# A change to a kernel

A Trainium2 kernel in Tile. Each change is traced through the code before it is run; then its result is given, and at the end why.

## The inputs

From the reference program:

~~~python
D_MODEL = 1024
BATCH = 1
SEQ = 128
DEPTH = 2
DEC_BATCH = 1
DEC_SEQ = 512
PAST_LEN = 128
GRID_W = 64
ATTN_BLOCK = 128
WINDOW = 128
SGU_CHUNK = 128
RET_CHUNK = 128
HEAD_DIM = 64
GROUP_WIDTH = D_MODEL // 4
A_HEADS = GROUP_WIDTH // HEAD_DIM
A_KV_HEADS = A_HEADS // 2
A_GROUP = A_HEADS // A_KV_HEADS
B_HEADS = 4
B_HEAD_DIM = GROUP_WIDTH // B_HEADS
C_HEADS = 4
C_HEAD_DIM = GROUP_WIDTH // C_HEADS
D_GROUPS = 4
D_GROUP_DIM = GROUP_WIDTH // D_GROUPS
POOL_WINDOWS = (2, 4, 8, 16)
D_FF = 2816
CONV_W = 3
ROPE_BASE = 10000.0
LN_EPS = 1e-5
NEG_INF = -1e30
SPLIT_SIZES = (GROUP_WIDTH, A_KV_HEADS * HEAD_DIM, A_KV_HEADS * HEAD_DIM,
               GROUP_WIDTH, GROUP_WIDTH,
               GROUP_WIDTH, GROUP_WIDTH, GROUP_WIDTH, GROUP_WIDTH, GROUP_WIDTH,
               GROUP_WIDTH)
IN_WIDTH = sum(SPLIT_SIZES)
kernel_name = "hybrid_prefix_diffusion_step"
F32 = jnp.float32
_first_inputs = setup_inputs
_narrow_inputs = setup_inputs
~~~

The reference program's inputs, by name, type and shape:

~~~text
x_prompt: float32 [1, 128, 1024]
x_sample: float32 [1, 512, 1024]
cache_attn_k: float32 [1, 2, 128, 2, 64]
cache_attn_v: float32 [1, 2, 128, 2, 64]
state_ret: float32 [1, 2, 2, 4, 64, 64]
c: float32 [1, 1024]
c_ctx: float32 [1024]
w_ada: float32 [2, 1024, 6144]
b_ada: float32 [2, 6144]
w_in: float32 [2, 1024, 2560]
w_out: float32 [2, 1024, 1024]
attn_sink: float32 [2, 4]
sgu_norm_w: float32 [2, 256]
sgu_norm_b: float32 [2, 256]
sgu_ws: float32 [2, 4, 128, 128]
sgu_bs: float32 [2, 4, 128]
ret_decay: float32 [2, 2, 4]
ret_gn_w: float32 [2, 2, 256]
pool_w: float32 [2, 4, 64, 64]
pool_scale: float32 [2, 256]
ffn_up: float32 [2, 1024, 5632]
ffn_conv_w: float32 [2, 3, 5632]
ffn_conv_b: float32 [2, 5632]
ffn_down: float32 [2, 2816, 1024]
ln_w: float32 [2, 2, 1024]
ln_b: float32 [2, 2, 1024]
~~~

## The kernel

This version passes the check below. Parts that the changes do not touch are left out, as marked.

~~~python
import math
from contextlib import ExitStack
import concourse.bass as bass
import concourse.tile as tile
from concourse import mybir
from concourse._compat import with_exitstack
F32 = mybir.dt.float32
F32R = mybir.dt.float32r
AF = mybir.ActivationFunctionType
ALU = mybir.AluOpType
AX = mybir.AxisListType
P = 128
D = 1024
KD = D // P
DEPTH = 2
NLAT = 512
DFF = 2816
KF = DFF // P
HD = 64
EPS = 1e-5
ALPHA = (2.0 * DEPTH) ** 0.25
SPLITS = (256, 128, 128, 256, 256, 256, 256, 256, 256, 256, 256)
OFFS = [sum(SPLITS[:i]) for i in range(len(SPLITS))]
O_QA, O_KA, O_VA, O_UB, O_VB, O_QC, O_KC, O_VC, O_GF, O_GB, O_PD = OFFS
POOL_WINDOWS = (2, 4, 8, 16)
W = 642
NT = 5
SPLIT_COL = 386
UW = 664
C_ID, C_BD, C_MASK, C_RELF, C_TRIF, C_RELB, C_TRIB = 0, 128, 256, 768, 896, 1024, 1152
C_IQ, C_KC, C_COS, C_SIN, C_PF = 1280, 1536, 1538, 2050, 2562
C_N = 2594
def tcol(t):
    return 0 if t == 0 else 130 + (t - 1) * P
def cond_of(t):
    return 0 if t == 0 else 1
# ... lines 37 to 66 left out
        tt = np.arange(n)
# ... lines 68 to 80 left out
):
    nc = tc.nc
    V, S, G, T = nc.vector, nc.scalar, nc.gpsimd, nc.tensor
    load, side = nc.sync.dma_start, nc.gpsimd.dma_start
    NW, NU = 12, 23
    one = ctx.enter_context(tc.tile_pool(name="one", bufs=1))
    par = ctx.enter_context(tc.tile_pool(name="par", bufs=2))
    stg = ctx.enter_context(tc.tile_pool(name="stg", bufs=3))
    wp = ctx.enter_context(tc.tile_pool(name="wp", bufs=NW))
    up = ctx.enter_context(tc.tile_pool(name="up", bufs=NU))
    sm = ctx.enter_context(tc.tile_pool(name="sm", bufs=8))
    pp = ctx.enter_context(tc.tile_pool(name="pp", bufs=8, space=bass.MemoryType.PSUM))
    drm = ctx.enter_context(tc.tile_pool(name="drm", bufs=2, space=bass.MemoryType.DRAM))
    cnt = [0]
    def nm(p):
        cnt[0] += 1
        return f"{p}{cnt[0]}"
    def unit(shape, name="u"):
        u = up.tile([P, UW], F32, tag="u", name=nm(name))[:, 0:math.prod(shape[1:])]
        if len(shape) == 3:
            u = u.rearrange("p (a b) -> p a b", b=shape[2])
        elif len(shape) == 4:
            u = u.rearrange("p (a b c) -> p a b c", b=shape[2], c=shape[3])
        return u
    def small(n, name="s"):
        return sm.tile([P, n], F32, tag=f"s{n}", name=nm(name))
    def bank(n=512, name="m"):
        return pp.tile([P, 512], F32, tag="m", name=nm(name))[:, 0:n]
    ident = one.tile([P, P], F32, name="ident")
    bd = one.tile([P, P], F32, name="bd")
    epsb = one.tile([P, 1], F32, name="epsb")
    mhalf = one.tile([P, 4], F32, name="mhalf")
    zero = one.tile([P, 2 * KD], F32, name="zero")
    hh = one.tile([P, KD, W], F32R, name="hh")
    hl = one.tile([P, KD, W], F32R, name="hl")
    y8 = one.tile([P, KD, W], F32, name="y8")
    cs = one.tile([P, KD, 2], F32, name="cs")
    scT = one.tile([P, KD, 32], F32, name="scT")
    hhf = hh.bitcast(F32)
# ... lines 120 to 124 left out
        V.tensor_copy(out=h[:, :, 128:130], in_=zero.rearrange("p (k c) -> p k c", c=2))
    class Cols:
        n = 2
        def __init__(self, src, c0, regroup=False):
            self.src, self.c0, self.regroup = src, c0, regroup
        def dma(self):
            self.st = stg.tile([P, KD, 256], F32, tag="st", name=nm("st"))
            load(out=self.st, in_=self.src[:, self.c0:self.c0 + 256].rearrange("(k p) c -> p k c", p=P))
        def view(self, u):
            if self.regroup:
                v = self.st.rearrange("p k (kv g d) -> p k kv g d", kv=2, g=2)[:, :, :, u, :]
                return v, (KD, P), lambda w: w.rearrange("p k (kv d) -> p k kv d", kv=2)
            return self.st[:, :, u * P:(u + 1) * P], (KD, P), None
    class Vals(Cols):
        def view(self, u):
            return self.st[:, 4 * u:4 * u + 4, :], (4, 256), None
    class Rows:
        def __init__(self, chunks):
            self.chunks, self.n = chunks, len(chunks) // 2
        def dma(self):
            self.st = stg.tile([P, 4, 512], F32, tag="st", name=nm("st"))
            for j, pieces in enumerate(self.chunks):
                for p0, p1, ap in pieces:
                    load(out=self.st[p0:p1, j, :], in_=ap)
        def view(self, u):
            return self.st[:, 2 * u:2 * u + 2, :], (2, 512), None
    class AdaStage:
        n = 0
        def __init__(self, l, b, k):
            self.l, self.b, self.k = l, b, k
        def dma(self):
            self.st = stg.tile([P, 4, 512], F32, tag="st", name=nm("st"))
            wv = w_ada[self.l].rearrange("(p k) (j n) -> k p j n", k=KD, n=512)
            load(out=self.st, in_=wv[self.k][:, 4 * self.b:4 * self.b + 4, :])
    def split(view, shape, sub, eng):
        wh = wp.tile([P] + list(shape), F32R, tag="w", name=nm("wh"))
        wl = wp.tile([P] + list(shape), F32R, tag="w", name=nm("wl"))
        oh, of, ol = wh, wh.bitcast(F32), wl
        if sub is not None:
            oh, of, ol = sub(oh), sub(of), sub(ol)
        S.activation(out=oh, in_=view, func=AF.Copy)
        eng.tensor_tensor(out=ol, in0=view, in1=of, op=ALU.subtract)
        return wh, wl
    class Stream:
        NB = 3
        def __init__(self):
            self.stages, self.i_dma, self.i_split, self.u_split = [], 0, 0, 0
            self.ready, self.live = [], 0
            self.pool_share = self.clock = self.count = 0
        def add(self, *st):
            self.stages += st
        def start(self):
            while self.i_dma < min(self.NB, len(self.stages)):
                self._dma()
        def _dma(self):
            if self.i_dma < len(self.stages):
                st = self.stages[self.i_dma]
                st.dma()
                st.born = self.clock
                self.i_dma += 1
        def advance(self, limit=99, age=2):
            self.clock += 1
            while self.i_split < self.i_dma and limit > 0:
                st = self.stages[self.i_split]
                if isinstance(st, AdaStage):
                    if self.clock - st.born < age:
                        break
                    ada_step(st)
                    self.i_split += 1
                    self._dma()
                    limit -= 1
                    continue
                if self.live >= NW // 2:
                    break
                self.count += 1
                eng = G if self.pool_share and self.count % self.pool_share == 0 else V
                self.ready.append(split(*st.view(self.u_split), eng))
                self.live += 1
                limit -= 1
                self.u_split += 1
                if self.u_split == st.n:
                    self.i_split += 1
                    self.u_split = 0
                    self._dma()
        def take(self):
            while not self.ready:
                self.advance(1, 0)
            return self.ready.pop(0)
        def free(self, n=1, limit=99):
            self.live -= n
            self.advance(limit)
    ws = Stream()
    class Ada:
        pass
    adas = {}
    def ada_new(l):
        a = Ada()
        a.modT = par.tile([P, 4, KD, 2], F32, tag="modT", name=nm("modT"))
        a.scratch = drm.tile([2, 2, D], F32, tag="gs", name=nm("gs"))
        adas[l] = a
# ... lines 225 to 242 left out
    pending = []
    def flush(now=False):
        for p in list(pending):
            p[0] -= 1
            if now or p[0] <= 0:
                pending.remove(p)
                p[1]()
# ... lines 250 to 261 left out
    def gate_tiles(a, gate, h):
        out = []
        for cnd in range(2):
            g = unit([P, 512], name="gate")
            side(out=g, in_=a.scratch[gate, cnd, h * 512:(h + 1) * 512].partition_broadcast(P))
            out.append(g)
        return out
    def params(l):
        rows = unit([P, P], name="prow")
        side(out=rows[0:16, :], in_=ln_w[l].rearrange("a (m p) -> (a m) p", p=P))
        side(out=rows[16:32, :], in_=ln_b[l].rearrange("a (m p) -> (a m) p", p=P))
        side(out=rows[32:34, :], in_=pool_scale[l].rearrange("(m p) -> m p", p=P))
        side(out=rows[34:38, :], in_=ret_gn_w[l].rearrange("a (m p) -> (a m) p", p=P))
        cr = unit([P, 2, P], name="crow")
        side(out=cr[0:88, 0, :], in_=ffn_conv_w[l, 0:2].rearrange("t (f p) -> (t f) p", p=P))
        side(out=cr[0:44, 1, :], in_=ffn_conv_w[l, 2].rearrange("(f p) -> f p", p=P))
        side(out=cr[44:88, 1, :], in_=ffn_conv_b[l].rearrange("(f p) -> f p", p=P))
        return rows, cr
    def params2(rc):
        rows, cr = rc
        pt = bank(name="prT")
        T.transpose(pt[:, 0:38], rows[0:38, :], ident[0:38, 0:38])
        T.transpose(pt[:, 128:216], cr[0:88, 0, :], ident[0:88, 0:88])
        T.transpose(pt[:, 256:344], cr[0:88, 1, :], ident[0:88, 0:88])
        prm = par.tile([P, 38], F32, tag="prm", name=nm("prm"))
        cwT = par.tile([P, 4, 44], F32, tag="cwT", name=nm("cwT"))
        V.tensor_copy(out=prm, in_=pt[:, 0:38])
        V.tensor_copy(out=cwT[:, 0:2, :], in_=pt[:, 128:216].rearrange("p (t f) -> p t f", t=2))
        V.tensor_copy(out=cwT[:, 2:4, :], in_=pt[:, 256:344].rearrange("p (t f) -> p t f", t=2))
        return prm, cwT
    def mods(a, prm_ln, which):
        sh, sc = a.modT[:, 2 * which], a.modT[:, 2 * which + 1]
        s = par.tile([P, KD, 2], F32, tag=f"ms{which}", name=nm("ms"))
        V.tensor_scalar(out=s, in0=sc, scalar1=1.0, scalar2=None, op0=ALU.add)
        if prm_ln is None:
            return s, sh
        w, bb = prm_ln
        bcol = par.tile([P, KD, 2], F32, tag=f"mb{which}", name=nm("mb"))
        V.tensor_tensor(out=bcol, in0=s, in1=bb.unsqueeze(2).to_broadcast([P, KD, 2]), op=ALU.mult)
        V.tensor_tensor(out=bcol, in0=bcol, in1=sh, op=ALU.add)
        V.tensor_tensor(out=s, in0=s, in1=w.unsqueeze(2).to_broadcast([P, KD, 2]), op=ALU.mult)
        return s, bcol
    def rstd_of(var, name="rs"):
        v = small(1, name + "v")
        V.tensor_scalar(out=v, in0=var, scalar1=EPS, scalar2=None, op0=ALU.add)
        r = small(1, name)
        G.tensor_tensor(out=r, in0=v, in1=mhalf[:, 0:1], op=ALU.pow)
        return r
    xs = {}
    res = {}
    stats = {}
    def load_res(src, h, only=None):
        for t in range(NT) if only is None else (only,):
            x = unit([P, 512], name="xr")
            side(out=x, in_=src(t)[:, h * 512:(h + 1) * 512])
            xs[t, h] = x
    def resid(t, h, ps, gates, scaled):
        x = xs[t, h]
        tmp = unit([P, 512], name="rt")
        V.tensor_tensor(out=tmp, in0=ps, in1=gates[cond_of(t)], op=ALU.mult)
        if scaled:
            V.tensor_tensor(out=x, in0=x, in1=tmp, op=ALU.add)
        else:
            V.scalar_tensor_tensor(out=x, in0=x, scalar=ALPHA, in1=tmp, op0=ALU.mult, op1=ALU.add)
        if h == 0:
            stats[t] = sm.tile([P, 2, 6], F32, tag="bn", name=nm("bn"))
        V.bn_stats(out=stats[t][:, h, :], in_=x)
    def moments(t):
        mv = small(2, "mv")
        V.bn_aggr(out=mv, in_=stats[t])
        v = small(1, "ve")
        V.tensor_scalar(out=v, in0=mv[:, 1:2], scalar1=EPS, scalar2=None, op0=ALU.add)
        r = small(1, "r")
        G.tensor_tensor(out=r, in0=v, in1=mhalf[:, 0:1], op=ALU.pow)
        return mv, r
    def norm(t):
        mv, r = moments(t)
        neg = small(1, "neg")
        V.tensor_scalar(out=neg, in0=mv[:, 0:1], scalar1=-1.0, scalar2=None, op0=ALU.mult)
        nb = small(1, "nb")
        G.tensor_tensor(out=nb, in0=neg, in1=r, op=ALU.mult)
        rn[t] = (r, nb)
    rn = {}
    def normalize(t):
        r, nb = rn.pop(t)
        for h in range(2):
            S.activation(out=xs[t, h], in_=xs[t, h], func=AF.Identity, scale=r, bias=nb)
    def norm_out(t, lnwb, dst):
        mv, r = moments(t)
        lw, lb = lnwb
        for h in range(2):
            x = xs.pop((t, h))
            V.scalar_tensor_tensor(out=x, in0=x, scalar=mv[:, 0:1], in1=lw[h], op0=ALU.subtract, op1=ALU.mult)
            V.scalar_tensor_tensor(out=x, in0=x, scalar=r, in1=lb[h], op0=ALU.mult, op1=ALU.add)
            load(out=dst(t)[:, h * 512:(h + 1) * 512], in_=x)
    def ln_bcast(l, i):
        out = []
        for src in (ln_w, ln_b):
            hs = []
            for h in range(2):
                u = unit([P, 512], name="lnb")
                side(out=u, in_=src[l, i, h * 512:(h + 1) * 512].partition_broadcast(P))
                hs.append(u)
            out.append(hs)
        return out
    def ln_scale(lnwb):
        for hs in lnwb:
            for u in hs:
                S.activation(out=u, in_=u, func=AF.Copy, scale=ALPHA)
    def affine(t, h, lnwb, dst):
        lw, lb = lnwb
        x = xs.pop((t, h))
        G.tensor_tensor(out=x, in0=x, in1=lw[h], op=ALU.mult)
        G.tensor_tensor(out=x, in0=x, in1=lb[h], op=ALU.add)
        side(out=dst[t][:, h * 512:(h + 1) * 512], in_=x)
    def to_h(t, sb):
        s, b = sb
        c = cond_of(t)
        c0 = tcol(t)
        pts = []
        for half in range(2):
            pt = bank(name="hT")
            for q in range(4):
                T.transpose(pt[:, q * P:(q + 1) * P], xs[t, half][:, q * P:(q + 1) * P], ident)
            pts.append(pt)
        h32 = [unit([P, 4, P], name="h32") for _ in range(2)]
        for half in range(2):
            for q in range(4):
                m = 4 * half + q
                src, dst = pts[half][:, q * P:(q + 1) * P], h32[half][:, q, :]
                if half == 0:
                    V.tensor_scalar(out=dst, in0=src, scalar1=s[:, m, c:c + 1], scalar2=b[:, m, c:c + 1],
                                    op0=ALU.mult, op1=ALU.add)
                else:
                    S.activation(out=dst, in_=src, func=AF.Identity, scale=s[:, m, c:c + 1], bias=b[:, m, c:c + 1])
            if half == 0:
                S.activation(out=hh[:, 0:4, c0:c0 + P], in_=h32[0], func=AF.Copy)
        V.tensor_tensor(out=hl[:, 0:4, c0:c0 + P], in0=h32[0], in1=hhf[:, 0:4, c0:c0 + P], op=ALU.subtract)
        V.tensor_copy(out=hh[:, 4:8, c0:c0 + P], in_=h32[1])
        V.tensor_tensor(out=hl[:, 4:8, c0:c0 + P], in0=h32[1], in1=hhf[:, 4:8, c0:c0 + P], op=ALU.subtract)
    GA, GB = (0, SPLIT_COL), (SPLIT_COL, W)
    def fm_mm(u, lo, hi):
        wh, wl = u
        ps = bank(hi - lo, name="fm")
        for k in range(KD):
            T.matmul(ps, wh[:, k, :], hh[:, k, lo:hi], start=(k == 0), stop=False)
            T.matmul(ps, wl[:, k, :], hh[:, k, lo:hi], start=False, stop=False)
            T.matmul(ps, wh[:, k, :], hl[:, k, lo:hi], start=False, stop=(k == KD - 1))
        return ps
    class Mix:
        pass
    def attn_setup(m, l):
        m.mask = unit([P, 512], name="mask")
        side(out=m.mask, in_=consts[:, C_MASK:C_MASK + 512])
        m.cos = unit([P, 512], name="cos")
        side(out=m.cos, in_=consts[:, C_COS:C_COS + 512])
        m.sin = unit([P, 512], name="sin")
        side(out=m.sin, in_=consts[:, C_SIN:C_SIN + 512])
        m.sink = par.tile([P, 4], F32, tag="sink", name=nm("sink"))
        side(out=m.sink, in_=attn_sink[l].partition_broadcast(P))
        ckv = unit([P, 3, P], name="ckv")
        side(out=ckv[:, 0, :], in_=cache_k[0, l].rearrange("s k d -> s (k d)"))
        side(out=ckv[:, 1, :], in_=cache_v[0, l].rearrange("s k d -> s (k d)"))
        m.ck, m.cv, m.ckT = ckv[:, 0, :], ckv[:, 1, :], ckv[:, 2, :]
    def attn_setup2(m):
        pt = bank(P, name="ckT")
        T.transpose(pt, m.ck, ident)
        V.tensor_copy(out=m.ckT, in_=pt)
    def ret_setup(m, l):
        rt = unit([P, 512], name="reltri")
        side(out=rt, in_=consts[:, C_RELF:C_RELF + 512])
        iq = unit([P, 258], name="iq")
        side(out=iq, in_=consts[:, C_IQ:C_IQ + 258])
        dec = par.tile([P, 8], F32, tag="dec", name=nm("dec"))
        side(out=dec, in_=ret_decay[l].rearrange("a h -> (a h)").partition_broadcast(P))
        s0s = []
        for d in range(2):
            s0 = sm.tile([P, 2, HD], F32, tag="S", name=nm("S"), bufs=10)
# ... lines 440 to 443 left out
        V.tensor_scalar(out=ab, in0=dec, scalar1=-1.0, scalar2=None, op0=ALU.mult)
        V.tensor_tensor(out=ab, in0=ab, in1=dec, op=ALU.min)
        tt = small(8, "tt")
        S.activation(out=tt, in_=ab, func=AF.Exp)
        yield
        q = small(8, "q")
        V.tensor_scalar(out=q, in0=tt, scalar1=2.0, scalar2=None, op0=ALU.add)
        V.reciprocal(out=q, in_=q)
        V.tensor_tensor(out=q, in0=q, in1=tt, op=ALU.mult)
        z = small(8, "z")
        V.tensor_tensor(out=z, in0=q, in1=q, op=ALU.mult)
        acc = small(8, "acc")
        V.tensor_scalar(out=acc, in0=z, scalar1=1.0 / 17, scalar2=1.0 / 15, op0=ALU.mult, op1=ALU.add)
# ... lines 457 to 459 left out
        V.scalar_tensor_tensor(out=acc, in0=acc, scalar=2.0, in1=q, op0=ALU.mult, op1=ALU.mult)
        lgb = par.tile([P, 8], F32, tag="lgb", name=nm("lgb"))
        V.tensor_scalar(out=lgb, in0=dec, scalar1=0.0, scalar2=None, op0=ALU.min)
        V.tensor_tensor(out=lgb, in0=lgb, in1=acc, op=ALU.subtract)
        lgp = par.tile([P, 4], F32, tag="lgp", name=nm("lgp"))
        lv = lgb.rearrange("p (m a) -> p m a", a=2)
        V.tensor_copy(out=lgp[0:64, :], in_=lv[0:64, :, 0])
        V.tensor_copy(out=lgp[64:128, :], in_=lv[64:128, :, 1])
        m.st = [{}, {}]
# ... lines 469 to 492 left out
        m.cd = par.tile([P, 4], F32, tag="cd", name=nm("cd"))
        S.activation(out=m.cd, in_=lgp, func=AF.Exp, scale=float(P))
        m.kd = par.tile([P, 8], F32, tag="kd", name=nm("kd"))
# ... lines 496 to 498 left out
        V.tensor_scalar(out=m.kd, in0=m.kd, scalar1=0.125, scalar2=None, op0=ALU.mult)
    def sgu_setup(m, l):
        w = unit([P, 4, P], name="ws")
        side(out=w, in_=sgu_ws[l].rearrange("h i j -> i h j"))
# ... lines 503 to 506 left out
        side(out=m.nwb[:, 0, :], in_=sgu_nw[l].partition_broadcast(P))
        side(out=m.nwb[:, 1, :], in_=sgu_nb[l].partition_broadcast(P))
# ... lines 509 to 513 left out
        S.activation(out=m.wsT, in_=pt.rearrange("p (h i) -> p h i", h=4), func=AF.Copy)
    def pool_setup(m, l):
        m.pw = par.tile([P, 2, HD], F32, tag="pw", name=nm("pw"))
        side(out=m.pw, in_=pool_w[l].rearrange("(t a) c d -> (a c) t d", a=2))
        m.pf = par.tile([P, 2, 2, 8], F32, tag="pf", name=nm("pf"))
        side(out=m.pf, in_=consts[:, C_PF:C_PF + 32].rearrange("p (t e c) -> p t e c", t=2, e=2))
    SWAP = [(i + 16) % 32 for i in range(32)]
    def rope(m, raw):
        sw = unit([P, NLAT], name="sw")
        V.stream_shuffle(out=sw, in_=raw[:, 130:W], mask=SWAP)
        V.tensor_tensor(out=sw, in0=sw, in1=m.sin, op=ALU.mult)
        G.tensor_tensor(out=raw[:, 130:W], in0=raw[:, 130:W], in1=m.cos, op=ALU.mult)
        V.tensor_tensor(out=raw[:, 130:W], in0=raw[:, 130:W], in1=sw, op=ALU.add)
# ... lines 527 to 534 left out
        side(out=new_v[0, l].rearrange("s k d -> s (k d)"), in_=m.v[:, 0, :])
# ... lines 536 to 538 left out
        S.activation(out=ko, in_=pt, func=AF.Copy)
        side(out=new_k[0, l].rearrange("s k d -> s (k d)"), in_=ko)
    def attn_block(m, t):
        c0 = tcol(t)
# ... lines 543 to 575 left out
        V.scalar_tensor_tensor(out=nm4, in0=mx, scalar=0.125, in1=m.sink, op0=ALU.mult, op1=ALU.max)
        es = small(4, "es")
        V.tensor_tensor(out=es, in0=m.sink, in1=nm4, op=ALU.subtract)
        V.tensor_scalar(out=nm4, in0=nm4, scalar1=-1.0, scalar2=None, op0=ALU.mult)
        yield
        S.activation(out=es, in_=es, func=AF.Exp)
# ... lines 582 to 585 left out
        V.tensor_tensor(out=sums, in0=sums, in1=es, op=ALU.add)
        V.reciprocal(out=sums, in_=sums)
# ... lines 588 to 590 left out
        for kv in range(2):
            yield
            for b0 in range(0, nb, 2):
# ... lines 594 to 599 left out
                PT = unit([P, len(bs_) * 256], name="PTs")
# ... lines 601 to 614 left out
        S.activation(out=y8[:, 0:2, c0:c0 + P], in_=po.rearrange("p (g q) -> p g q", g=2), func=AF.Copy)
    def tm_mm(t, units):
        ps = bank(256, name="tm")
        c0 = tcol(t)
        for k in range(KD):
            wh, wl = units[k // 4]
            T.matmul(ps, hh[:, k, c0:c0 + P], wh[:, k % 4, :], start=(k == 0), stop=False)
            T.matmul(ps, hh[:, k, c0:c0 + P], wl[:, k % 4, :], start=False, stop=False)
            T.matmul(ps, hl[:, k, c0:c0 + P], wh[:, k % 4, :], start=False, stop=(k == KD - 1))
        return ps
    def vb_out(m, t, ps):
        bn = sm.tile([P, 6], F32, tag="bn1", name=nm("bn1"))
        V.bn_stats(out=bn, in_=ps)
        mv = small(2, "mv")
        V.bn_aggr(out=mv, in_=bn)
# ... lines 630 to 633 left out
        V.tensor_scalar(out=v, in0=ps, scalar1=mv[:, 0:1], scalar2=r, op0=ALU.subtract, op1=ALU.mult)
# ... lines 635 to 654 left out
    def sgu(m):
        for t0, n in ((0, 1), (1, 4)):
            for p in range(2):
                ps = bank(n * P, name="sg")
                for i in range(n):
                    for a in range(2):
                        h = 2 * p + a
                        T.matmul(ps[a * HD:(a + 1) * HD, i * P:(i + 1) * P], m.vn[t0 + i][:, h * HD:(h + 1) * HD],
                                 m.wsT[:, h, :], start=True, stop=True, tile_position=(0, a * HD))
                c0 = tcol(t0)
                V.tensor_tensor(out=y8[:, 2 + p, c0:c0 + n * P].rearrange("p (n i) -> p n i", n=n),
                                in0=ps.rearrange("p (n i) -> p n i", n=n),
                                in1=m.bs[:, p:p + 1, :].to_broadcast([P, n, P]), op=ALU.add)
    def sgu_gate(p, ps, lo, hi):
        for a, b in ((lo, min(hi, P)), (max(lo, 130), hi)):
            if a < b:
                V.tensor_tensor(out=y8[:, 2 + p, a:b], in0=ps[:, a - lo:b - lo], in1=y8[:, 2 + p, a:b], op=ALU.mult)
    def ret_step(m, d, t, kv):
        s1 = sm.tile([P, 2, HD], F32, tag="S", name=nm("S"), bufs=10)
        for p in range(2):
            V.scalar_tensor_tensor(out=s1[:, p, :], in0=m.st[d][t][:, p, :],
                                   scalar=m.cd[:, d * 2 + p:d * 2 + p + 1],
                                   in1=kv[:, p, :], op0=ALU.mult, op1=ALU.add)
        return s1
    def ret_states(m, l):
        kvp = {}
        prev = None
        def products(t, kt, dirs):
# ... lines 683 to 701 left out
            elif t > 1:
                kk = sm.tile([P, 2, HD], F32, tag="S", name=nm("KV"), bufs=10)
# ... lines 704 to 776 left out
    def pool_in(ps_a, ps_b):
        x = unit([P, 664], name="px")
        for a, b in ((0, 8), (136, 144), (656, 664)):
            G.memset(x[:, a:b], 0.0)
        S.activation(out=x[:, 8:136], in_=ps_a[:, 0:P], func=AF.Copy)
        S.activation(out=x[:, 144:400], in_=ps_a[:, 130:386], func=AF.Copy)
        S.activation(out=x[:, 400:656], in_=ps_b, func=AF.Copy)
        return x
    def pool_mix(m, prm, pt, x):
        n = 664
        lo, hi = 1, n
# ... lines 788 to 821 left out
    def lane(*gens):
        lanes.append(list(gens))
    def tick():
        flush()
        if late:
            late.pop(0)()
        for ln in list(lanes):
            while ln:
                try:
                    next(ln[0])
                    break
                except StopIteration:
                    ln.pop(0)
                    if ln:
                        continue
                    break
            if not ln:
                lanes.remove(ln)
    def mixers(l, m, prm):
        attn_setup(m, l)
        pool_setup(m, l)
        m.vn, m.vc, m.g, m.scored = {}, {}, {}, 0
        us = []
        raws = [y8[:, 0, :], y8[:, 1, :], unit([P, W], name="k"), unit([P, W], name="v")]
        for i in range(4):
            us.append(ws.take())
            ps = fm_mm(us[i], *GA)
            S.activation(out=raws[i][:, 0:SPLIT_COL], in_=ps, func=AF.Copy)
            yield "start"
        attn_setup2(m)
        lane(ret_setup(m, l))
# ... lines 853 to 860 left out
        def keep(o):
            u = ws.take()
            ps = fm_mm(u, *GA)
            S.activation(out=o[:, 0:SPLIT_COL], in_=ps, func=AF.Copy)
            tick()
            ps = fm_mm(u, *GB)
            V.tensor_copy(out=o[:, SPLIT_COL:W], in_=ps)
            ws.free()
            tick()
            return o
        def vals(fn):
            u2 = [ws.take(), ws.take()]
            for t in range(NT):
                fn(m, t, tm_mm(t, u2))
                if t == NT - 1:
                    ws.free(2)
                tick()
# ... lines 878 to 930 left out
        uu = [ws.take(), ws.take()]
        pa = [fm_mm(u, *GA) for u in uu]
        sgu(m)
        for p in range(2):
            sgu_gate(p, pa[p], *GA)
        tick()
        for p in range(2):
            ps = fm_mm(uu[p], *GB)
            sgu_gate(p, ps, *GB)
            ws.free()
            tick()
        while lanes:
            tick()
    def conv_a(cwT, f, ps):
        n = SPLIT_COL
        o = unit([P, W], name="cv")
        S.activation(out=o[:, 0:n], in_=ps, func=AF.Identity, scale=cwT[:, 1, f:f + 1], bias=cwT[:, 3, f:f + 1])
        V.scalar_tensor_tensor(out=o[:, 1:n], in0=ps[:, 0:n - 1], scalar=cwT[:, 0, f:f + 1], in1=o[:, 1:n],
                               op0=ALU.mult, op1=ALU.add)
        V.scalar_tensor_tensor(out=o[:, 0:n - 1], in0=ps[:, 1:n], scalar=cwT[:, 2, f:f + 1], in1=o[:, 0:n - 1],
                               op0=ALU.mult, op1=ALU.add)
        bnd = small(1, "bnd")
        V.tensor_scalar(out=bnd, in0=ps[:, n - 1:n], scalar1=cwT[:, 0, f:f + 1], scalar2=cwT[:, 3, f:f + 1],
                        op0=ALU.mult, op1=ALU.add)
        return o, bnd
    def conv_b(cwT, f, ps, o, bnd):
        n = W - SPLIT_COL
        ob = o[:, SPLIT_COL:W]
        S.activation(out=ob[:, 1:n], in_=ps[:, 1:n], func=AF.Identity, scale=cwT[:, 1, f:f + 1], bias=cwT[:, 3, f:f + 1])
        V.scalar_tensor_tensor(out=ob[:, 0:1], in0=ps[:, 0:1], scalar=cwT[:, 1, f:f + 1], in1=bnd,
                               op0=ALU.mult, op1=ALU.add)
        V.scalar_tensor_tensor(out=ob[:, 1:n], in0=ps[:, 0:n - 1], scalar=cwT[:, 0, f:f + 1], in1=ob[:, 1:n],
                               op0=ALU.mult, op1=ALU.add)
        V.scalar_tensor_tensor(out=o[:, SPLIT_COL - 1:W - 1], in0=ps, scalar=cwT[:, 2, f:f + 1],
                               in1=o[:, SPLIT_COL - 1:W - 1], op0=ALU.mult, op1=ALU.add)
    def wout_chunk(l, k, h):
        c = slice(h * 512, h * 512 + 512)
        if k >= 2:
            return [(0, P, w_out[l, k * P:(k + 1) * P, c])]
        return [(kv * HD, kv * HD + HD, w_out[l, kv * P + k * HD:kv * P + (k + 1) * HD, c]) for kv in range(2)]
    for k in range(KD):
        ws.add(AdaStage(0, 0, k))
    for l in range(DEPTH):
        win = w_in[l]
        fill = [AdaStage(0, b, k) for b in (1, 2) for k in range(KD)] if l == 0 else []
        for st in (Cols(win, O_QA, True), Cols(win, O_KA), Cols(win, O_KC), Vals(win, O_VC), Cols(win, O_QC),
                   Cols(win, O_GF), Cols(win, O_GB), Cols(win, O_PD), Vals(win, O_VB), Cols(win, O_UB)):
            ws.add(st)
            if st.src is win and st.c0 != O_QA:
                ws.add(*fill[:2])
                fill = fill[2:]
        for h in range(2):
# ... lines 983 to 990 left out
        for h in range(2):
            for k0 in range(0, KF, 4):
                ws.add(Rows([[(0, P, ffn_down[l, k * P:(k + 1) * P, h * 512:h * 512 + 512])]
                             for k in range(k0, min(k0 + 4, KF))]))
    def x_in(t):
        return x_prompt[0] if t == 0 else x_sample[0, (t - 1) * P:t * P, :]
    def y_out(t):
        return y_prompt[0] if t == 0 else y_sample[0, (t - 1) * P:t * P, :]
    load(out=cs[:, :, 0], in_=c_ctx.rearrange("(p k) -> p k", k=KD))
    load(out=cs[:, :, 1], in_=c_lat[0].rearrange("(p k) -> p k", k=KD))
    side(out=ident, in_=consts[:, C_ID:C_ID + P])
    ws.start()
    for t in range(NT):
        load_res(x_in, 0, t)
        load_res(x_in, 1, t)
    rc = params(0)
    S.activation(out=scT[:, :, 0:2], in_=cs, func=AF.Silu)
    for t in range(NT):
        ws.advance(1, 0)
        for h in range(2):
            pt = bank(name="xT")
            for q in range(4):
                T.transpose(pt[:, q * P:(q + 1) * P], xs[t, h][:, q * P:(q + 1) * P], ident)
            dst = y8[:, 4 * h:4 * h + 4, tcol(t):tcol(t) + P]
            if h == 0:
                V.tensor_copy(out=dst, in_=pt.rearrange("p (q c) -> p q c", q=4))
            else:
                S.activation(out=dst, in_=pt.rearrange("p (q c) -> p q c", q=4), func=AF.Copy)
    prm, cwT = params2(rc)
    ws.advance(KD - NT, 0)
    flush(True)
    sb = mods(adas[0], None, 0)
    prev = None
    for i, (segs, k) in enumerate([(g, k) for g in (((0, 0, P), (1, 130, SPLIT_COL)), ((1, SPLIT_COL, W),))
                                   for k in range(KD)] + [(None, None)]):
        if segs is not None:
            for c, a, b in segs:
                sc_, sh_ = sb[0][:, k, c:c + 1], sb[1][:, k, c:c + 1]
                S.activation(out=hh[:, k, a:b], in_=y8[:, k, a:b], func=AF.Identity, scale=sc_, bias=sh_)
                V.tensor_scalar(out=y8[:, k, a:b], in0=y8[:, k, a:b], scalar1=sc_, scalar2=sh_,
                                op0=ALU.mult, op1=ALU.add)
        if prev is not None:
            for c, a, b in prev[0]:
                V.tensor_tensor(out=hl[:, prev[1], a:b], in0=y8[:, prev[1], a:b], in1=hhf[:, prev[1], a:b],
                                op=ALU.subtract)
        prev = (segs, k)
        if i in (3, 7):
            ws.pool_share = 1
            ws.advance(1)
            ws.pool_share = 0
    ws.advance()
    side(out=bd, in_=consts[:, C_BD:C_BD + P])
    for l in range(DEPTH):
        m = Mix()
        for i, _ in enumerate(mixers(l, m, prm)):
            if i and late:
                late.pop(0)()
        sf = mods(adas[l], (prm[:, 0:8], prm[:, 16:24]), 1)
        xd = drm.tile([NT, P, D], F32, tag="xd", name=nm("xd"))
        src = x_in if l == 0 else (lambda t, x=xd_prev: x[t])
        gates = [gate_tiles(adas[l], 0, 0)]
        load_res(src, 0)
        gates.append(gate_tiles(adas[l], 0, 1))
        load_res(src, 1)
        lnb = ln_bcast(l, 0)
        for h in range(2):
            if h == 1:
                ln_scale(lnb)
            us = [ws.take() for _ in range(4)]
            for t in range(NT):
                c0 = tcol(t)
                if h == 0:
                    for tt in ([0, 1] if t == 0 else [t + 1] if t + 1 < NT else []):
                        c1 = tcol(tt)
                        S.activation(out=hh[:, :, c1:c1 + P], in_=y8[:, :, c1:c1 + P], func=AF.Copy)
                        V.tensor_tensor(out=hl[:, :, c1:c1 + P], in0=y8[:, :, c1:c1 + P], in1=hhf[:, :, c1:c1 + P],
                                        op=ALU.subtract)
                ps = bank(name="wo")
                for k in range(KD):
                    wh, wl = us[k // 2]
                    T.matmul(ps, hh[:, k, c0:c0 + P], wh[:, k % 2, :], start=(k == 0), stop=False)
                    T.matmul(ps, hh[:, k, c0:c0 + P], wl[:, k % 2, :], start=False, stop=False)
                    T.matmul(ps, hl[:, k, c0:c0 + P], wh[:, k % 2, :], start=False, stop=(k == KD - 1))
                    if h == 1 and k == 3:
                        if t > 1:
                            to_h(t - 2, sf)
                        if t > 0:
                            normalize(t - 1)
                resid(t, h, ps, gates[h], l > 0)
                if h == 1:
                    norm(t)
                if t == NT - 1:
                    ws.free(4)
        late += [lambda: (to_h(NT - 2, sf), normalize(NT - 1)), lambda: to_h(NT - 1, sf)]
        late += [lambda t=t, h=h: affine(t, h, lnb, xd) for t in range(NT) for h in range(2)]
        LAG = 3
        act, outs, queue = [], {}, []
# ... lines 1088 to 1091 left out
        def act_split(k, a, b):
            S.activation(out=hh[:, k % KD, a:b], in_=act[k][:, a:b], func=AF.Copy)
            V.tensor_tensor(out=hl[:, k % KD, a:b], in0=act[k][:, a:b], in1=hhf[:, k % KD, a:b], op=ALU.subtract)
# ... lines 1095 to 1119 left out
        EARLY = 4
        def early_rest():
            for j in range(EARLY):
                act_split(j, SPLIT_COL, W)
# ... lines 1124 to 1134 left out
        xd_prev = drm.tile([NT, P, D], F32, tag="xd", name=nm("xd"))
        TAIL, FIRST = 8, 2
        steps = [(h, k) for h in range(2) for k in range(KF)]
        def prep(i):
            if i < len(steps):
                k = steps[i][1]
                act_split(k, 0, P)
                act_split(k, 130, W)
        AHEAD = EARLY
        done = AHEAD
        us = {}
        def dmm(ps, t, k):
            c0 = tcol(t)
            wh, wl = us[k // 2]
            s_ = k % KD
            T.matmul(ps, hh[:, s_, c0:c0 + P], wh[:, k % 2, :], start=(k == 0), stop=False)
            T.matmul(ps, hh[:, s_, c0:c0 + P], wl[:, k % 2, :], start=False, stop=False)
            T.matmul(ps, hl[:, s_, c0:c0 + P], wh[:, k % 2, :], start=False, stop=(k == KF - 1))
        for h in range(2):
# ... lines 1154 to 1156 left out
            for k in range(KF):
# ... lines 1158 to 1161 left out
                if k == FIRST - 1:
                    for ts in (range(3), range(3, NT)):
                        for kk in range(FIRST):
                            for t in ts:
                                dmm(pss[t], t, kk)
                    for kk in range(FIRST - 1):
                        if kk % 2 == 1:
                            ws.free()
                        prep(done)
                        done += 1
                else:
                    for t in range(NT):
                        dmm(pss[t], t, k)
                if k % 2 == 1:
                    ws.free()
                if done < len(steps):
                    prep(done)
                    done += 1
                if h == 1 and owed:
                    owed.pop(0)()
                if h == 1 and k == 9:
                    gates = gate_tiles(adas[l], 1, 1)
                    load_res(lambda t, x=xd: x[t], 1)
                if h == 1 and k == 11:
                    lnb = ln_bcast(l, 1)
                if h == 1 and k == cut - 1 and nxt:
                    ln_scale(lnb)
            while h == 1 and done < len(steps):
                prep(done)
                done += 1
            if h == 0:
                if nxt:
                    prm2, cwT2 = params2(rc)
                owed = [lambda t=t, ps=pss[t], g=gates: resid(t, 0, ps, g, True) for t in range(NT)]
                owed.pop(0)()
                owed.pop(0)()
                continue
            for t in range(NT):
                for k in range(cut, KF):
                    dmm(pss[t], t, k)
                    if nxt and k == cut + TAIL // 2:
                        if t > 1:
                            to_h(t - 2, sb)
                        if t > 0:
                            normalize(t - 1)
# ... lines 1207 to 1217 left out
_INS = ['x_prompt', 'x_sample', 'cache_attn_k', 'cache_attn_v', 'state_ret', 'c', 'c_ctx',
# ... lines 1219 to 1221 left out
_OUTS = [(1, P, D), (1, NLAT, D), (1, DEPTH, P, 2, HD), (1, DEPTH, P, 2, HD), (1, DEPTH, 2, 4, HD, HD)]
def kernel(**inputs):
# ... lines 1224 to 1231 left out
    for name, a in feeds:
        a = _np.ascontiguousarray(a)
        arrays[f"in_{name}_dram"] = a
        args.append(nc.dram_tensor(f"in_{name}_dram", a.shape, _mybir.dt.from_np(a.dtype), kind="ExternalInput").ap())
    for i, shape in enumerate(_OUTS):
        args.append(nc.dram_tensor(f"out_{i}_dram", shape, F32, kind="ExternalOutput").ap())
# ... lines 1238 to 1242 left out
~~~

## The check

Each version is built for the chip and then run in the instruction-level simulator with its race detector on. The run must end, and the outputs must be finite and agree with the reference within bounds. A version can fail by a data race, a semaphore race, a deadlock, NaN or inf, wrong values, a read of memory that it has not written, or a refusal by the build. The simulator fills memory that was never written with NaN and refuses most reads of bytes that still belong to an earlier tile. Tile gives a tile its slot at its first write; tiles of one tag take their slots in the order in which the code first writes them, while other ready work may be reordered; a deadlock over slots is found when the kernel is built.

## Change 1, to the kernel above

~~~diff
--- before.py
+++ after.py
@@ -148,6 +148,10 @@
                     load(out=self.st[p0:p1, j, :], in_=ap)
         def view(self, u):
             return self.st[:, 2 * u:2 * u + 2, :], (2, 512), None
+    class Later:
+        n = 0
+        def __init__(self, dma):
+            self.dma = dma
     class AdaStage:
         n = 0
         def __init__(self, l, b, k):
@@ -186,6 +190,10 @@
             self.clock += 1
             while self.i_split < self.i_dma and limit > 0:
                 st = self.stages[self.i_split]
+                if isinstance(st, Later):
+                    self.i_split += 1
+                    self._dma()
+                    continue
                 if isinstance(st, AdaStage):
                     if self.clock - st.born < age:
                         break
@@ -277,18 +285,18 @@
         side(out=cr[0:44, 1, :], in_=ffn_conv_w[l, 2].rearrange("(f p) -> f p", p=P))
         side(out=cr[44:88, 1, :], in_=ffn_conv_b[l].rearrange("(f p) -> f p", p=P))
         return rows, cr
-    def params2(rc):
+    def params_tiles():
+        return (par.tile([P, 38], F32, tag="prm", name=nm("prm")),
+                par.tile([P, 4, 44], F32, tag="cwT", name=nm("cwT")))
+    def params2(rc, prm, cwT):
         rows, cr = rc
         pt = bank(name="prT")
         T.transpose(pt[:, 0:38], rows[0:38, :], ident[0:38, 0:38])
         T.transpose(pt[:, 128:216], cr[0:88, 0, :], ident[0:88, 0:88])
         T.transpose(pt[:, 256:344], cr[0:88, 1, :], ident[0:88, 0:88])
-        prm = par.tile([P, 38], F32, tag="prm", name=nm("prm"))
-        cwT = par.tile([P, 4, 44], F32, tag="cwT", name=nm("cwT"))
         V.tensor_copy(out=prm, in_=pt[:, 0:38])
         V.tensor_copy(out=cwT[:, 0:2, :], in_=pt[:, 128:216].rearrange("p (t f) -> p t f", t=2))
         V.tensor_copy(out=cwT[:, 2:4, :], in_=pt[:, 256:344].rearrange("p (t f) -> p t f", t=2))
-        return prm, cwT
     def mods(a, prm_ln, which):
         sh, sc = a.modT[:, 2 * which], a.modT[:, 2 * which + 1]
         s = par.tile([P, KD, 2], F32, tag=f"ms{which}", name=nm("ms"))
@@ -310,15 +318,19 @@
     xs = {}
     res = {}
     stats = {}
-    def load_res(src, h, only=None):
+    def load_res(src, h, only=None, dma=None):
         for t in range(NT) if only is None else (only,):
             x = unit([P, 512], name="xr")
-            side(out=x, in_=src(t)[:, h * 512:(h + 1) * 512])
+            (dma or side)(out=x, in_=src(t)[:, h * 512:(h + 1) * 512])
             xs[t, h] = x
-    def resid(t, h, ps, gates, scaled):
-        x = xs[t, h]
+    def gated(t, ps, gates):
         tmp = unit([P, 512], name="rt")
         V.tensor_tensor(out=tmp, in0=ps, in1=gates[cond_of(t)], op=ALU.mult)
+        return tmp
+    def resid(t, h, ps, gates, scaled, tmp=None):
+        x = xs[t, h]
+        if tmp is None:
+            tmp = gated(t, ps, gates)
         if scaled:
             V.tensor_tensor(out=x, in0=x, in1=tmp, op=ALU.add)
         else:
@@ -367,7 +379,7 @@
     def ln_scale(lnwb):
         for hs in lnwb:
             for u in hs:
-                S.activation(out=u, in_=u, func=AF.Copy, scale=ALPHA)
+                G.tensor_scalar(out=u, in0=u, scalar1=ALPHA, scalar2=None, op0=ALU.mult)
     def affine(t, h, lnwb, dst):
         lw, lb = lnwb
         x = xs.pop((t, h))
@@ -400,14 +412,16 @@
         V.tensor_copy(out=hh[:, 4:8, c0:c0 + P], in_=h32[1])
         V.tensor_tensor(out=hl[:, 4:8, c0:c0 + P], in0=h32[1], in1=hhf[:, 4:8, c0:c0 + P], op=ALU.subtract)
     GA, GB = (0, SPLIT_COL), (SPLIT_COL, W)
+    def fm_mms(us, lo, hi):
+        pss = [bank(hi - lo, name="fm") for _ in us]
+        for k in range(KD):
+            for (wh, wl), ps in zip(us, pss):
+                T.matmul(ps, wh[:, k, :], hh[:, k, lo:hi], start=(k == 0), stop=False)
+                T.matmul(ps, wl[:, k, :], hh[:, k, lo:hi], start=False, stop=False)
+                T.matmul(ps, wh[:, k, :], hl[:, k, lo:hi], start=False, stop=(k == KD - 1))
+        return pss
     def fm_mm(u, lo, hi):
-        wh, wl = u
-        ps = bank(hi - lo, name="fm")
-        for k in range(KD):
-            T.matmul(ps, wh[:, k, :], hh[:, k, lo:hi], start=(k == 0), stop=False)
-            T.matmul(ps, wl[:, k, :], hh[:, k, lo:hi], start=False, stop=False)
-            T.matmul(ps, wh[:, k, :], hl[:, k, lo:hi], start=False, stop=(k == KD - 1))
-        return ps
+        return fm_mms([u], lo, hi)[0]
     class Mix:
         pass
     def attn_setup(m, l):
@@ -841,12 +855,14 @@
         attn_setup(m, l)
         pool_setup(m, l)
         m.vn, m.vc, m.g, m.scored = {}, {}, {}, 0
-        us = []
         raws = [y8[:, 0, :], y8[:, 1, :], unit([P, W], name="k"), unit([P, W], name="v")]
+        us = [ws.take(), ws.take()]
+        pss = fm_mms(us, *GA)
         for i in range(4):
-            us.append(ws.take())
-            ps = fm_mm(us[i], *GA)
-            S.activation(out=raws[i][:, 0:SPLIT_COL], in_=ps, func=AF.Copy)
+            if i > 1:
+                us.append(ws.take())
+                pss.append(fm_mm(us[i], *GA))
+            S.activation(out=raws[i][:, 0:SPLIT_COL], in_=pss[i], func=AF.Copy)
             yield "start"
         attn_setup2(m)
         lane(ret_setup(m, l))
@@ -933,14 +949,19 @@
         sgu(m)
         for p in range(2):
             sgu_gate(p, pa[p], *GA)
-        tick()
+        while lanes:
+            tick()
+        y_split(0)
+        y_split(1)
         for p in range(2):
             ps = fm_mm(uu[p], *GB)
             sgu_gate(p, ps, *GB)
             ws.free()
             tick()
-        while lanes:
-            tick()
+    def y_split(t):
+        c = slice(tcol(t), tcol(t) + P)
+        S.activation(out=hh[:, :, c], in_=y8[:, :, c], func=AF.Copy)
+        V.tensor_tensor(out=hl[:, :, c], in0=y8[:, :, c], in1=hhf[:, :, c], op=ALU.subtract)
     def conv_a(cwT, f, ps):
         n = SPLIT_COL
         o = unit([P, W], name="cv")
@@ -970,12 +991,18 @@
         return [(kv * HD, kv * HD + HD, w_out[l, kv * P + k * HD:kv * P + (k + 1) * HD, c]) for kv in range(2)]
     for k in range(KD):
         ws.add(AdaStage(0, 0, k))
+    def x_rest():
+        for t in (3, 4):
+            load_res(x_in, 0, t, load)
+            load_res(x_in, 1, t, load)
     for l in range(DEPTH):
         win = w_in[l]
         fill = [AdaStage(0, b, k) for b in (1, 2) for k in range(KD)] if l == 0 else []
         for st in (Cols(win, O_QA, True), Cols(win, O_KA), Cols(win, O_KC), Vals(win, O_VC), Cols(win, O_QC),
                    Cols(win, O_GF), Cols(win, O_GB), Cols(win, O_PD), Vals(win, O_VB), Cols(win, O_UB)):
             ws.add(st)
+            if l == 0 and st.c0 == O_KA:
+                ws.add(Later(x_rest))
             if st.src is win and st.c0 != O_QA:
                 ws.add(*fill[:2])
                 fill = fill[2:]
@@ -996,17 +1023,7 @@
         return x_prompt[0] if t == 0 else x_sample[0, (t - 1) * P:t * P, :]
     def y_out(t):
         return y_prompt[0] if t == 0 else y_sample[0, (t - 1) * P:t * P, :]
-    load(out=cs[:, :, 0], in_=c_ctx.rearrange("(p k) -> p k", k=KD))
-    load(out=cs[:, :, 1], in_=c_lat[0].rearrange("(p k) -> p k", k=KD))
-    side(out=ident, in_=consts[:, C_ID:C_ID + P])
-    ws.start()
-    for t in range(NT):
-        load_res(x_in, 0, t)
-        load_res(x_in, 1, t)
-    rc = params(0)
-    S.activation(out=scT[:, :, 0:2], in_=cs, func=AF.Silu)
-    for t in range(NT):
-        ws.advance(1, 0)
+    def x_fm(t):
         for h in range(2):
             pt = bank(name="xT")
             for q in range(4):
@@ -1016,36 +1033,48 @@
                 V.tensor_copy(out=dst, in_=pt.rearrange("p (q c) -> p q c", q=4))
             else:
                 S.activation(out=dst, in_=pt.rearrange("p (q c) -> p q c", q=4), func=AF.Copy)
-    prm, cwT = params2(rc)
-    ws.advance(KD - NT, 0)
+    def h_first(segs, between=None):
+        prev = None
+        for k in list(range(KD)) + [None]:
+            if k is not None:
+                for c, a, b in segs:
+                    sc_, sh_ = sb[0][:, k, c:c + 1], sb[1][:, k, c:c + 1]
+                    S.activation(out=hh[:, k, a:b], in_=y8[:, k, a:b], func=AF.Identity, scale=sc_, bias=sh_)
+                    (V, G)[k % 2].tensor_scalar(out=y8[:, k, a:b], in0=y8[:, k, a:b], scalar1=sc_, scalar2=sh_,
+                                                op0=ALU.mult, op1=ALU.add)
+            if prev is not None:
+                for c, a, b in segs:
+                    V.tensor_tensor(out=hl[:, prev, a:b], in0=y8[:, prev, a:b], in1=hhf[:, prev, a:b],
+                                    op=ALU.subtract)
+            prev = k
+            if between:
+                between(k)
+    load(out=cs[:, :, 0], in_=c_ctx.rearrange("(p k) -> p k", k=KD))
+    load(out=cs[:, :, 1], in_=c_lat[0].rearrange("(p k) -> p k", k=KD))
+    side(out=ident, in_=consts[:, C_ID:C_ID + P])
+    for t in range(3):
+        load_res(x_in, 0, t, load)
+        load_res(x_in, 1, t, load)
+    ws.start()
+    S.activation(out=scT[:, :, 0:2], in_=cs, func=AF.Silu)
+    for t in range(3):
+        ws.advance(1, 0)
+        x_fm(t)
+    ws.advance(KD - 3, 0)
+    rc = params(0)
     flush(True)
     sb = mods(adas[0], None, 0)
-    prev = None
-    for i, (segs, k) in enumerate([(g, k) for g in (((0, 0, P), (1, 130, SPLIT_COL)), ((1, SPLIT_COL, W),))
-                                   for k in range(KD)] + [(None, None)]):
-        if segs is not None:
-            for c, a, b in segs:
-                sc_, sh_ = sb[0][:, k, c:c + 1], sb[1][:, k, c:c + 1]
-                S.activation(out=hh[:, k, a:b], in_=y8[:, k, a:b], func=AF.Identity, scale=sc_, bias=sh_)
-                V.tensor_scalar(out=y8[:, k, a:b], in0=y8[:, k, a:b], scalar1=sc_, scalar2=sh_,
-                                op0=ALU.mult, op1=ALU.add)
-        if prev is not None:
-            for c, a, b in prev[0]:
-                V.tensor_tensor(out=hl[:, prev[1], a:b], in0=y8[:, prev[1], a:b], in1=hhf[:, prev[1], a:b],
-                                op=ALU.subtract)
-        prev = (segs, k)
-        if i in (3, 7):
-            ws.pool_share = 1
-            ws.advance(1)
-            ws.pool_share = 0
-    ws.advance()
+    ws.advance(1)
+    h_first(((0, 0, P), (1, 130, SPLIT_COL)), lambda k: ws.advance(1) if k in (3, 7) else None)
+    prm, cwT = params_tiles()
+    late += [lambda: x_fm(3), lambda: (x_fm(4), params2(rc, prm, cwT)),
+             lambda: h_first(((1, SPLIT_COL, W),))]
     side(out=bd, in_=consts[:, C_BD:C_BD + P])
     for l in range(DEPTH):
         m = Mix()
         for i, _ in enumerate(mixers(l, m, prm)):
             if i and late:
                 late.pop(0)()
-        sf = mods(adas[l], (prm[:, 0:8], prm[:, 16:24]), 1)
         xd = drm.tile([NT, P, D], F32, tag="xd", name=nm("xd"))
         src = x_in if l == 0 else (lambda t, x=xd_prev: x[t])
         gates = [gate_tiles(adas[l], 0, 0)]
@@ -1055,23 +1084,22 @@
         lnb = ln_bcast(l, 0)
         for h in range(2):
             if h == 1:
+                sf = mods(adas[l], (prm[:, 0:8], prm[:, 16:24]), 1)
                 ln_scale(lnb)
             us = [ws.take() for _ in range(4)]
             for t in range(NT):
                 c0 = tcol(t)
-                if h == 0:
-                    for tt in ([0, 1] if t == 0 else [t + 1] if t + 1 < NT else []):
-                        c1 = tcol(tt)
-                        S.activation(out=hh[:, :, c1:c1 + P], in_=y8[:, :, c1:c1 + P], func=AF.Copy)
-                        V.tensor_tensor(out=hl[:, :, c1:c1 + P], in0=y8[:, :, c1:c1 + P], in1=hhf[:, :, c1:c1 + P],
-                                        op=ALU.subtract)
+                if h == 0 and 0 < t < NT - 1:
+                    y_split(t + 1)
                 ps = bank(name="wo")
                 for k in range(KD):
                     wh, wl = us[k // 2]
                     T.matmul(ps, hh[:, k, c0:c0 + P], wh[:, k % 2, :], start=(k == 0), stop=False)
                     T.matmul(ps, hh[:, k, c0:c0 + P], wl[:, k % 2, :], start=False, stop=False)
                     T.matmul(ps, hl[:, k, c0:c0 + P], wh[:, k % 2, :], start=False, stop=(k == KD - 1))
-                    if h == 1 and k == 3:
+                    if h == 0 and t == NT - 1 and k % 2 == 1:
+                        ws.free()
+                    if h == 1 and k == 1:
                         if t > 1:
                             to_h(t - 2, sf)
                         if t > 0:
@@ -1079,8 +1107,8 @@
                 resid(t, h, ps, gates[h], l > 0)
                 if h == 1:
                     norm(t)
-                if t == NT - 1:
-                    ws.free(4)
+                    if t == NT - 1:
+                        ws.free(4)
         late += [lambda: (to_h(NT - 2, sf), normalize(NT - 1)), lambda: to_h(NT - 1, sf)]
         late += [lambda t=t, h=h: affine(t, h, lnb, xd) for t in range(NT) for h in range(2)]
         LAG = 3
@@ -1140,8 +1168,7 @@
                 k = steps[i][1]
                 act_split(k, 0, P)
                 act_split(k, 130, W)
-        AHEAD = EARLY
-        done = AHEAD
+        AHEAD, done = 6, EARLY
         us = {}
         def dmm(ps, t, k):
             c0 = tcol(t)
@@ -1164,21 +1191,21 @@
                         for kk in range(FIRST):
                             for t in ts:
                                 dmm(pss[t], t, kk)
-                    for kk in range(FIRST - 1):
-                        if kk % 2 == 1:
-                            ws.free()
-                        prep(done)
-                        done += 1
                 else:
                     for t in range(NT):
                         dmm(pss[t], t, k)
+                if h == 0 and k == KF - 1:
+                    tmps = [gated(t, pss[t], gates) for t in range(2)] + [None] * 3
                 if k % 2 == 1:
                     ws.free()
-                if done < len(steps):
+                while done < min(len(steps), h * KF + k + 1 + AHEAD):
                     prep(done)
                     done += 1
                 if h == 1 and owed:
                     owed.pop(0)()
+                if h == 1 and k == 7 and nxt:
+                    prm2, cwT2 = params_tiles()
+                    params2(rc, prm2, cwT2)
                 if h == 1 and k == 9:
                     gates = gate_tiles(adas[l], 1, 1)
                     load_res(lambda t, x=xd: x[t], 1)
@@ -1190,16 +1217,14 @@
                 prep(done)
                 done += 1
             if h == 0:
-                if nxt:
-                    prm2, cwT2 = params2(rc)
-                owed = [lambda t=t, ps=pss[t], g=gates: resid(t, 0, ps, g, True) for t in range(NT)]
+                owed = [lambda t=t, ps=pss[t], g=gates, x=tmps[t]: resid(t, 0, ps, g, True, x) for t in range(NT)]
                 owed.pop(0)()
                 owed.pop(0)()
                 continue
             for t in range(NT):
                 for k in range(cut, KF):
                     dmm(pss[t], t, k)
-                    if nxt and k == cut + TAIL // 2:
+                    if nxt and k == cut + 1:
                         if t > 1:
                             to_h(t - 2, sb)
                         if t > 0:
~~~

### Trace

1. The hunks, in order.
- `Later`: a stream stage with `n = 0` and a supplied `dma`; `advance` steps over it.
- `params_tiles`/`params2`: tags `prm`, `cwT` (2 buffers), one bank.
- `load_res` gains a queue; `gated` is split out of `resid` (tag `u`).
- `ln_scale` moves from S to G.
- `fm_mms`: several banks interleaved over k.
- `mixers`: two units at once at the head; lanes drained and `y_split(0)`, `y_split(1)` placed before the last GB products.
- `x_rest`, `x_fm`, `h_first`: the prologue handles t = 0..2; tokens 3, 4 go to `late`.
- Output projection: `sf` moves to h == 1, `y_split(t + 1)`, a free at each odd k, hook at k == 1.
- Down projection: `AHEAD, done = 6, EARLY`, early `tmps`, `params2` at h == 1, k == 7, hook at `cut + 1`.

2. `Later`. The stages are eight `AdaStage` (0..7), QA (8), KA (9), `Later` (10). `start` issues 0, 1, 2; each completed stage issues one more. Three `ws.advance(1, 0)` and `ws.advance(KD - 3, 0)` complete 8, so `i_dma` is 11 and `x_rest` has run: xs[3,*] and xs[4,*] have loads before `late` is filled. `x_in` is defined before `ws.start()`, so the name resolves. `advance` skips the stage without calling `view`, and takes no `stg` slot.

3. Stream counts at the head. `ws.advance(1)` splits QA unit 0, `between` at k = 3 QA unit 1, at k = 7 KA unit 0: three ready. `mixers` takes two, then the third, then `take` runs `advance(1, 0)`, which finds live = 3 < 6 and splits KA unit 1. Does any take spin? Live is 4 after them, below `NW // 2`, so no.

4. The late list. The generator yields "start" at i = 0..3; `if i and late` pops at i = 1, 2, 3: `x_fm(3)`, `x_fm(4)` with `params2`, then `h_first` over 386:642. All precede `attn_setup2` and hence the unseen GB products of lines 853 to 860. `sb`, `rc`, `prm` still name layer 0's objects then.

5. Does y8 clash? `raws[0]` and `raws[1]` are y8 rows 0 and 1, written at columns 0:386 at i = 0 and 1. `x_fm(3)` writes 386:514, `x_fm(4)` 514:642, and `h_first` reads and rewrites 386:642 only. `h_first` on 0:128 and 130:386 was emitted before `mixers`. The ranges are disjoint, so neither input is spoilt. Each GA product reads hh columns 0:386, whose 128:130 come from the zero copy.

6. G operands. `(V, G)[k % 2].tensor_scalar` takes y8 and two [P,1] scalars from `sb`, all SBUF fp32. `ln_scale` on G multiplies an SBUF unit in place. The Trainium skill bars GpSimd from PSUM; none is here. The hl subtraction reads y8 one k later on V, and Tile waits for G's write.

7. `fm_mms`. Two `bank` tiles hold two groups, each with `start` at k = 0. A clear covers one 2 KiB bank by the Trainium skill's PSUM page, and the tiles are in different banks, so interleaving leaves each sum intact. 386 columns fit 512.

8. `y_split` in `mixers`. It writes hh 0:128 and 130:258. Are those columns still needed? The remaining products are `fm_mm(uu[p], *GB)` over 386:642; `pa` was emitted earlier. Is y8 final there? `sgu_gate(p, pa[p], *GA)` covers 0:386, and `while lanes: tick()` exhausts the generators that write the other rows. The later `sgu_gate` on GB touches only 386 up. `y_split` is defined before `mixers` is called. The output projection then adds t = 2, 3, 4 at t = 1, 2, 3, each one token ahead of its matmuls.

9. Ticks also drive `flush`. With L ticks needed to empty the lanes, the old total was max(3, L), the new one L + 2: a smaller count arises only for L = 0. `ada_finish` is left out, so its delay cannot be read; the ready count is otherwise not reduced.

10. Frees in the output projection. At t = 4, h = 0, `ws.free()` comes after k = 1, 3, 5, 7, which are the last uses of us[0], us[1], us[2], us[3]. Four frees replace `free(4)`, and h == 1 keeps `ws.free(4)`. New split tiles reuse slots whose readers are all already written in the code. The hook at k == 1 runs `to_h(t - 2)`, writing columns of a token whose h == 1 matmuls are done, from an xs normalised in the previous trip.

11. `AHEAD` 6 with hh slot `k % KD`. k = 0 must be skipped by an unseen line, since the k == 1 branch does its products. At k = 1: done runs 4 to 8, preparing 4..7 in slots 4..7. Middle, k = 10: prepares 16, slot 0, last read at k = 8. Wrap: the end of k = 16 prepares step 22, that is (1,0), slot 0, held by k = 16, whose five `dmm` are just emitted. k = 21 prepares step 27, (1,5), slot 5, held by k = 21, just read. In h = 1, k = 1 prepares (1,6) and (1,7) in slots 6, 7, held by 14, 15, long read. Six is precisely the largest lead the wrap allows, since 22 mod 8 = 6. For h = 1 the tail keeps `cut`..21; with cut 14 those are eight distinct slots, and `while h == 1 and done < len(steps)` fills 20 and 21 into slots 4, 5 after 12, 13 were read. (The value of `cut` is in left-out lines.)

12. The removed block `for kk in range(FIRST - 1)` had one trip, kk = 0, with no `free`; its prep is absorbed by the `while`. Frees are unchanged.

13. `tmps`. At h == 0, k == 21, pss[0] and pss[1] have all 22 products, so `gated` reads closed sums. `gates` is the value which `owed` captures right after, with no assignment between. `owed` passes x = tmps[t]; for t = 2..4 it is None and `resid` forms its own. Each product is added once.

14. Slots under tag `u`. `rc` for the next layer is now held until k == 7 of h == 1, and five `rt` tiles appear before it is read. Could 23 slots fill? The tiles behind `act` are set in left-out lines 1095 to 1119, so the total cannot be formed. Earlier preps release `act` tiles sooner, two steps ahead of before, which works the other way. In the prologue at most 6 + 4 + 2 + 1 units precede the mixers' six: 19 of 23.

15. Banks at h == 1. The three free banks serve `range(3)`; `tmps` releases two h = 0 banks before `range(3, NT)` needs them. By k = 7 `owed` has been emptied at k = 1, 2, 3, so 5 + 1 banks are used. `prm2` is written at k = 7, before the next layer; `sf` reads `prm` after `late` wrote it.

16. Weighing: no printed line yields a stale or missing operand. The riskiest new access is the prep of (1,0) into hh slot 0 at k = 16, closed by `while done < min(len(steps), h * KF + k + 1 + AHEAD)` standing after the `dmm` calls. The residual risk is a slot deadlock over `u` from the longer-held `rc`. The forecast is that the version passes.

Verdict before the run: it passes the check (chance of passing: 71 in 100).

### Result

The version passed the check.

## Why change 1 passed

A near version deadlocked:

~~~text
DeadlockException: Deadlock detected!
Tile wh490_2935 (needed by I-2937, InstActivation from kernel.py::165) is waiting for a slot of tag 'w' of pool 'wp' (bufs=12); all of that tag's slots are held by wh435_2671, wh438_2701, wh473_2877, wh475_2887, wh478_2899, wh480_2909, wl436_2672, wl439_2702, wl474_2878, wl476_2888, wl479_2900, wl481_2910.
Tile st494_2943 (needed by I-2944, InstDMACopy from kernel.py::132) is waiting for a slot of tag 'st' of pool 'stg' (bufs=3); all of that tag's slots are held by st477_2891, st482_2913, st487_2928.
If the tiles on a line above must be live at the same time, raise bufs= for their tag or give some of them another tag.
[cut]
~~~

From that version to this one (the hunks that bear on the fault; 12 others are left out):

~~~diff
--- before.py
+++ after.py
@@ -1087,6 +1108,6 @@
                 if h == 1:
                     norm(t)
-                if t == NT - 1:
-                    ws.free(4)
+                    if t == NT - 1:
+                        ws.free(4)
         late += [lambda: (to_h(NT - 2, sf), normalize(NT - 1)), lambda: to_h(NT - 1, sf)]
         late += [lambda t=t, h=h: affine(t, h, lnb, xd) for t in range(NT) for h in range(2)]
~~~

The easiest place to break was the count `live` in the stream of split weights. `split` writes two tiles of tag `w` per unit, `bufs=NW` gives 12 slots, and `if self.live >= NW // 2` stops at six units. That guard is right only if each taken unit is freed once.

Change 1 frees the four units of the output projection one at a time at h == 0: `if h == 0 and t == NT - 1 and k % 2 == 1` runs at k = 1, 3, 5, 7. It therefore moves `if t == NT - 1: ws.free(4)` under `if h == 1`. Each half then frees four of four.

The near version kept the outer `ws.free(4)` for both halves; with the four single frees, which no printed hunk adds, h == 0 took four units and freed eight. `live` ended four too low, and the guard could admit ten units into room for six. The message fits: six wh/wl pairs hold all 12 slots, and wh490_2935, a seventh, waits. Likely its write stands before the uses that would release a pair; the cut message does not show the whole cycle. The wait for tag `st` is likely a follow-on, since the stuck split reads a stage.

The rule on slots comes from the check's text and the message; the count comes from the code. The deadlock was found while the near version was being built, so no chip is concerned.

The trace in hindsight. Step 10 decided it: it counted four single frees at h == 0 and saw that h == 1 keeps `ws.free(4)`. It did not say that one surplus free would defeat the six-unit guard, and step 16 named the hh wrap as riskiest instead. The recounts hold: 11 stages issued, step 22 prepared after k = 16, and 19 of 23 units.

Steps 8, 9, 11, 14 and 15 rested partly on left-out lines: the lane bodies, the `flush` delay, `cut`, the `act` tiles and the setting of `pss`. For this build and run, the pass settles the doubt over tag `u` with the longer-held `rc`, and the unseen tick counts.

To carry over. When a bulk release of counted units becomes single releases on one branch, check that the old bulk call no longer runs on that branch, and recount takes against frees against the guard that protects the slots.
